# A change to a kernel

A Trainium2 kernel in raw Bass. Each change is traced through the code before it is run; then its result is given, and at the end why.

## The inputs

From the reference program:

~~~python
D_MODEL = 1024
BATCH = 1
SEQ = 4096
DEPTH = 1
DEC_BATCH = 1
DEC_SEQ = 64
PAST_LEN = 4096
CHUNK = 64
RET_HEADS = 4
RET_DK = D_MODEL // 8
RET_DV = D_MODEL // 8
RET_WIDTH = RET_HEADS * RET_DV
ATT_HEAD_DIM = 64
ATT_Q_HEADS = (D_MODEL // 2) // ATT_HEAD_DIM
ATT_KV_HEADS = 2
ATT_GROUP = ATT_Q_HEADS // ATT_KV_HEADS
ATT_WIDTH = ATT_Q_HEADS * ATT_HEAD_DIM
WINDOW = 128
MIX_WIDTH = RET_WIDTH + ATT_WIDTH
IN_WIDTH = (2 * RET_HEADS * RET_DK + RET_HEADS * RET_DV + RET_WIDTH
            + ATT_WIDTH + 2 * ATT_KV_HEADS * ATT_HEAD_DIM + ATT_WIDTH)
ROPE_BASE = 10000.0
NORM_EPS = 1e-6
GN_EPS = 1e-5
kernel_name = "hymba_retention_swa_sink_stream_step"
_drawn_inputs = setup_inputs
def setup_inputs(seed: int = 0) -> dict:
    key = jax.random.key(seed)
    ks = jax.random.split(key, 16)
    f = jnp.float32
    D = D_MODEL
    x_prompt = jax.random.normal(ks[0], (BATCH, SEQ, D), f)
    x_sample = jax.random.normal(ks[1], (DEC_BATCH, DEC_SEQ, D), f)
    c_prompt = jax.random.normal(ks[2], (BATCH, D), f)
    c_sample = jax.random.normal(ks[3], (DEC_BATCH, D), f)
    state_ret = 0.5 * jax.random.normal(ks[4], (DEPTH, DEC_BATCH, RET_HEADS, RET_DK, RET_DV), f)
    cache_k = jax.random.normal(ks[5], (DEPTH, DEC_BATCH, WINDOW, ATT_KV_HEADS, ATT_HEAD_DIM), f)
    cache_v = jax.random.normal(ks[6], (DEPTH, DEC_BATCH, WINDOW, ATT_KV_HEADS, ATT_HEAD_DIM), f)
    norm_g = 1.0 + 0.02 * jax.random.normal(ks[7], (DEPTH, D), f)
    w_ada = 0.5 * jax.random.normal(ks[8], (DEPTH, D, 3 * D), f) * D ** -0.5
    b_ada = 0.01 * jax.random.normal(ks[9], (DEPTH, 3 * D), f)
    w_in = jax.random.normal(ks[10], (DEPTH, D, IN_WIDTH), f) * D ** -0.5
    sink = 0.5 * jax.random.normal(ks[11], (DEPTH, ATT_Q_HEADS), f)
    w_out = jax.random.normal(ks[12], (DEPTH, MIX_WIDTH, D), f) * MIX_WIDTH ** -0.5
    final_g = 1.0 + 0.02 * jax.random.normal(ks[13], (D,), f)
    return {"x_prompt": x_prompt, "x_sample": x_sample, "c_prompt": c_prompt, "c_sample": c_sample,
            "state_ret": state_ret, "cache_k": cache_k, "cache_v": cache_v,
            "norm_g": norm_g, "w_ada": w_ada, "b_ada": b_ada, "w_in": w_in, "sink": sink,
            "w_out": w_out, "final_g": final_g}
def setup_inputs(seed=0):
    import zlib
    import numpy as np
    out = dict(_drawn_inputs(seed))
    spreads = {}
    factors = {'sink': 38.765, 'final_g': 7.524}
    for name, (base, spread) in spreads.items():
        noise = np.random.default_rng([zlib.crc32(name.encode()), seed]).standard_normal(out[name].shape)
        drawn = base * np.exp(spread * noise) if base else spread * noise
        out[name] = __import__('jax').numpy.asarray(drawn.astype(out[name].dtype))
    for name, factor in factors.items():
        out[name] = (out[name] * factor).astype(out[name].dtype)
    return out
~~~

## The kernel

This version passes the check below. Parts that the changes do not touch are left out, as marked.

~~~python
import itertools
from contextlib import ExitStack
import concourse.bass as bass
from concourse import mybir
F32 = mybir.dt.float32
F32R = mybir.dt.float32r
ALU = mybir.AluOpType
ACT = mybir.ActivationFunctionType
P = 128
D = 1024
KC = D // P
SEQ = 4096
NT = SEQ // P
SAMPLE = NT
# ... lines 15 to 28 left out
def build_program(nc, x_prompt, x_sample, c_prompt, c_sample, state_ret, cache_k, cache_v, norm_g, w_ada,
# ... lines 30 to 34 left out
    with ctx:
        def sb(name, shape, dt=F32, where=ctx):
            return where.enter_context(nc.sbuf_tensor(name, shape, dt))
        def sem(name):
            return ctx.enter_context(nc.semaphore(name))
        wh = sb("wh", [P, 4, KC, COLS], F32R)
        wl = sb("wl", [P, 4, KC, COLS], F32R)
        hf = sb("hf", [P, KC, P])
        hh0 = sb("hh0", [P, KC, P], F32R)
# ... lines 44 to 61 left out
        stage4 = sb("stage4", [P, 2048], F32, opening)
        opening.close()
        hh1 = sb("hh1", [P, KC, P], F32R, phase_a)
        hl1 = sb("hl1", [P, KC, P], F32R, phase_a)
# ... lines 66 to 93 left out
        c_wide = k_t[:, 0:KC * 32].rearrange("p (k c) -> p k c", k=KC)
        bias_rows = sb("bias_rows", [P, COLS], F32, phase_a)
        phase_a.close()
        wkvh = sb("wkvh", [P, KC, KV], F32R)
        wkvl = sb("wkvl", [P, KC, KV], F32R)
# ... lines 99 to 114 left out
        yh = sb("yh", [P, KC, P], F32R)
        yl = sb("yl", [P, KC, P], F32R)
# ... lines 117 to 132 left out
        hf_flat = hf[:, 0:4, :].rearrange("p k r -> p (k r)")
        hhs, hls = [hh0, hh1], [hl0, hl1]
        stages = [stage01[:, 0], stage01[:, 1], stage23[:, 0], stage23[:, 1], stage4[:, :]]
        bank = [ctx.enter_context(nc.psum_tensor(f"bank{i}", [P, COLS], F32)) for i in range(8)]
        za0, za1, xb0, xb1, qs_b, ky_b, out_b, upd_b = bank
        swap = xb1
        x_banks = (xb0, xb1), (out_b, upd_b)
        qv_b, kg_b, out0_b, out1_b = bank[0:4]
# ... lines 141 to 147 stand in the diff
        w_hi_done, w_lo_done, gate_rows, gate_stored, b_rows_loaded = (
            sem(n) for n in ("w_hi_done", "w_lo_done", "gate_rows", "gate_stored", "b_rows_loaded"))
        x_loaded, rope_loaded, h_stored, yr_stored = (sem(n) for n in ("x_loaded", "rope_loaded", "h_stored", "yr_stored"))
        ssq_done, rstd_mean, rstd_done, xn_done, x_transposed, h_done, hi_done, lo_done = (
            sem(n) for n in ("ssq_done", "rstd_mean", "rstd_done", "xn_done", "x_transposed", "h_done", "hi_done", "lo_done"))
        za_ready = sem("za_ready")
        zq_read, q_done, qt_done, zk_read, k_done, k_transposed, kt_done = (
            sem(n) for n in ("zq_read", "q_done", "qt_done", "zk_read", "k_done", "k_transposed", "kt_done"))
        q_mul, k_mul = sem("q_mul"), sem("k_mul")
        vdec_done, v_done, rg_tanh, rg_done, s_ready, st_done, out_ready, upd_ready, state_done = (
            sem(n) for n in ("vdec_done", "v_done", "rg_tanh", "rg_done", "s_ready", "st_done", "out_ready",
                             "upd_ready", "state_done"))
        gn_stat_done, gn_mv_done, gn_var_done, gn_rstd_done, gn_done, yr_done = (
            sem(n) for n in ("gn_stat_done", "gn_mv_done", "gn_var_done", "gn_rstd_done", "gn_done", "yr_done"))
        state_out, wide_set = sem("state_out"), sem("wide_set")
        rows_cleared, h_front, hi_front, lo_front = sem("rows_cleared"), sem("h_front"), sem("hi_front"), sem("lo_front")
        fixed_loaded, out_tab_loaded, last_yr_loaded, hb_loaded, yr_loaded, cache_loaded, newer_loaded, older_v_loaded, kv_out = (
            sem(n) for n in ("fixed_loaded", "out_tab_loaded", "last_yr_loaded", "hb_loaded", "yr_loaded", "cache_loaded", "newer_loaded",
                             "older_v_loaded", "kv_out"))
        xb_loaded = [sem(f"xb{u}_loaded") for u in range(2)]
        y_stored = [sem(f"y{u}_stored") for u in range(2)]
        b_set, b_split, bh_hi, zb_ready = (sem(n) for n in ("b_set", "b_split", "bh_hi", "zb_ready"))
        kv_done, aq_done, qk_turned, qk_hi, qk_lo, v_shifted, old_turned = (
            sem(n) for n in ("kv_done", "aq_done", "qk_turned", "qk_hi", "qk_lo", "v_shifted", "old_turned"))
        aqk_stored, aqk_loaded, g_stored, g_loaded = (
            sem(n) for n in ("aqk_stored", "aqk_loaded", "g_stored", "g_loaded"))
        p_stored = [sem(f"p{half}_stored") for half in range(2)]
        p_loaded = [sem(f"p{half}_loaded") for half in range(2)]
        sb_ready, max_done, bias_done, sarg_done, exp_done, pt_done, pv_ready = (
            sem(n) for n in ("sb_ready", "max_done", "bias_done", "sarg_done", "exp_done", "pt_done", "pv_ready"))
        ag_tanh, ag_done, den_done, rden_done, gate_scaled, gate_turned, ya_done, ya_hi, ya_lo = (
            sem(n) for n in ("ag_tanh", "ag_done", "den_done", "rden_done", "gate_scaled", "gate_turned", "ya_done",
                             "ya_hi", "ya_lo"))
        yr_turned, first_masked = sem("yr_turned"), sem("first_masked")
        q_stored, q_loaded, q_turned = sem("q_stored"), sem("q_loaded"), sem("q_turned")
        k_stored, k_loaded = sem("k_stored"), sem("k_loaded")
        xn_stored, xp_loaded, x_turned = sem("xn_stored"), sem("xp_loaded"), sem("x_turned")
        yr_hi, yr_split, o0_ready, o1_ready, o0_read, o1_read, x0_added, x1_added = (
            sem(n) for n in ("yr_hi", "yr_split", "o0_ready", "o1_ready", "o0_read", "o1_read", "x0_added", "x1_added"))
        fsq0_done, fsq_done, fsum_done, fmean_done, frstd_done, fin_done = (
            sem(n) for n in ("fsq0_done", "fsq_done", "fsum_done", "fmean_done", "frstd_done", "fin_done"))
        block = ctx.enter_context(nc.Block())
        def wait(eng, s, value):
            if not (isinstance(value, int) and value <= 0):
                eng.wait_ge(s, value)
        def phase_a_over(eng):
            eng.wait_ge(yr_done, SAMPLE + 1)
            eng.wait_ge(yr_stored, 16 * (SAMPLE + 1))
            eng.wait_ge(state_out, 32)
# ... lines 197 to 201 left out
        w_ada_k = w_ada.rearrange("(p k) n -> p k n", k=KC)
        pieces = [("ada", w_ada_k[:, k, 0:2 * D]) for k in range(KC)]
# ... lines 204 to 214 left out
        for n in range(len(pieces)):
            s = n % 4 if n < N_EARLY else n % 2
            if KC + 4 <= n < KC + 8:
                s = (4, 0, 1, 2)[n - KC - 4]
# ... lines 219 to 222 left out
        split_no = {n: i for i, n in enumerate(split_pieces)}
        ada_no = {n: i for i, n in enumerate(n for n, p in enumerate(pieces) if p[0] in ("ada", "gate"))}
        def stage_view(n):
            ap = stages[slot_of[n]]
            if pieces[n][0] == "ada":
                return ap
            width = {"w": COLS, "gate": D, "kv": KV}[pieces[n][0]]
            return ap.rearrange("p (k n) -> p k n", n=width)
# ... lines 231 to 237 stand in the diff
            before = [m for m in range(n) if slot_of[m] == slot_of[n]]
            if before:
                wait_piece_used(eng, before[-1])
            if isinstance(pieces[n][1], list):
                for g, src in enumerate(pieces[n][1]):
                    eng.dma_start(stage_view(n)[g * HD:(g + 1) * HD], src).then_inc(stage_loaded[slot_of[n]], 16)
            else:
                eng.dma_start(stage_view(n), pieces[n][1]).then_inc(stage_loaded[slot_of[n]], 16)
        def arrived(eng, n):
            eng.wait_ge(stage_loaded[slot_of[n]], 16 * turn_of[n])
        def part_of(n, low):
            if pieces[n][0] == "kv":
                return (wkvl if low else wkvh)[:, :, :]
            g, k = pieces[n][2:]
            return (wl if low else wh)[:, g, k:k + 4, :]
        def free_of_phase_a(eng, n):
            if n > N_EARLY:
                eng.wait_ge(za_ready, 4 * SAMPLE + pieces[n][2] + 1)
        def split_hi(act, n):
            arrived(act, n)
            free_of_phase_a(act, n)
# ... lines 259 to 271 stand in the diff
            for t in range(2 * lead):
                slot(t // 2, t % 2)
            with eng.Fori(lead, NT // 2 - 1) as i:
# ... lines 275 to 284 left out
        def h_of(i, t):
            return (yh, yl) if static(i) and t == 1 else (hh0, hl0)
        def y_of(i, t):
            return (hh0, hl0) if static(i) and t == SAMPLE else (yh, yl)
# ... lines 289 to 299 left out
        def weighed(i, t, c):
            second = kg_b if static(i) and (t == 0 or t >= NT - 1) else out0_b
# ... lines 302 to 304 left out
        def ag_bank(i, t):
            return (out0_b, out1_b)[t] if static(i) and t <= 1 else kg_b
        def static(i):
            return isinstance(i, int)
# ... lines 309 to 311 left out
        def _(sp):
            for c, src in enumerate((c_prompt, c_sample)):
                sp.dma_start(c_in[:, c, :], src.rearrange("b (p k) -> (b p) k", k=KC)).then_inc(c_loaded, 16)
# ... lines 315 to 325 left out
            for n in range(4, FIRST_W + 2):
# ... lines 327 to 329 left out
            for n in range(FIRST_W + 2, FIRST_W + 4):
                load_piece(sp, n)
            sp.wait_ge(h_done, 1)
            sp.wait_ge(h_front, 1)
            sp.dma_start(h_dram[0], hf[:, :, :].rearrange("p k r -> p (k r)")).then_inc(h_stored, 16)
# ... lines 335 to 337 left out
            for n in range(FIRST_W + 4, FIRST_GATE):
                load_piece(sp, n)
            sp.dma_start(decay[:, :], decay_tab).then_inc(decay_loaded, 16)
# ... lines 341 to 345 left out
            def slot(i, u):
                t = 2 * i + u
                if static(i) and t == SAMPLE:
# ... lines 349 to 352 left out
                    sp.dma_start(hf[:, :, :].rearrange("p k r -> p (k r)"), h_dram[0]).then_inc(hb_loaded, 16)
# ... lines 354 to 373 left out
                if not static(i) or t + 1 <= SAMPLE:
                    wait(sp, h_done, t + 2)
                    sp.dma_start(h_dram[t + 1], hf[:, :, :].rearrange("p k r -> p (k r)")).then_inc(h_stored, 16)
                    wait(sp, zk_read, t + 1)
                    sp.dma_start(rope[:, :], rope_tab[t + 1]).then_inc(rope_loaded, 16)
                if static(i) and t == SAMPLE + 1:
                    sp.wait_ge(b_split, 1)
                    sp.dma_start(hf[:, :, :].rearrange("p k r -> p (k r)"), h_dram[1]).then_inc(hb_loaded, 16)
# ... lines 382 to 390 left out
                if static(i) and t < 4:
                    load_piece(sp, FIRST_GATE + t)
# ... lines 393 to 419 left out
            def aqk_out(i, u):
                t = 2 * i + u
                wait(sp, kv_done, t + 1)
# ... lines 423 to 426 left out
                if static(i) and t in (NT - 1, SAMPLE):
                    k_new, v_new = (k_prompt, v_prompt) if t == NT - 1 else (k_sample, v_sample)
                    sp.dma_start(k_new.rearrange("p (b c) -> p b c", b=4), key_rows(slice(0, P))).then_inc(kv_out, 16)
                    sp.dma_start(v_new, v_rows[u][:, :]).then_inc(kv_out, 16)
            def aqk_in(i, u):
                t = 2 * i + u
                wait(sp, aqk_stored, 4 * 16 * (t + 1))
                if static(i) and t in (NT - 1, SAMPLE):
                    sp.wait_ge(kv_out, 32 * (t - NT + 2))
                sp.dma_start(aqk_row[:, :, :].rearrange("p b n -> p (b n)"), aqk_dram[t]).then_inc(aqk_loaded, 16)
# ... lines 437 to 445 left out
            aqk_in(0, 0)
# ... lines 447 to 450 left out
            def slot_b(i, u):
# ... lines 452 to 456 left out
                if not static(i) or 1 <= t < SAMPLE:
                    wait(sp, b_split, t + 1)
                    sp.dma_start(hf[:, :, :].rearrange("p k r -> p (k r)"), h_dram[t + 1]).then_inc(hb_loaded, 16)
                if static(i) and t == SAMPLE:
                    sp.wait_ge(qk_turned, t)
                    sp.dma_start(key_rows(slice(0, HALF)), cache_k[HALF:P, :].rearrange("p (b c) -> p b c", b=4)
# ... lines 463 to 465 left out
                if static(i) and t == SAMPLE + 1:
                    sp.wait_ge(pv_ready, t - 1)
                    for again in range(2):
# ... lines 469 to 479 stand in the diff
                if mid:
                    p_back(*prev, 1)
                    wait(sp, gate_scaled, t)
                    store_blocks(g_dram[t - 1], a_gates[1 - u][:, :].rearrange("p (b n) -> p b n", b=4), g_stored)
                if front and not starting:
                    aqk_in(i, u)
# ... lines 486 to 522 left out
        def _(pool):
# ... lines 524 to 530 left out
            def prep(i, u):
                t = 2 * i + u
                wait(pool, ssq_done, t + 1)
                nc.gpsimd.tensor_tensor(meansq, ssq[:, 0:1], norm_eps, ALU.add).then_inc(rstd_mean, 1)
                wait(pool, rstd_mean, t + 1)
                wait(pool, xn_done, t)
# ... lines 537 to 543 stand in the diff
                    wait(pool, gn_done, t - 1)
                    nc.gpsimd.tensor_tensor(gn_var, gn_mv[:, :, 1], gn_eps, ALU.add).then_inc(gn_var_done, 1)
                    wait(pool, gn_var_done, t)
                    nc.gpsimd.tensor_tensor(gn_rstd, gn_var, neg_half[:, 0:4], ALU.pow).then_inc(gn_rstd_done, 1)
                if static(i) and t == NT - 2:
                    pool.wait_ge(xn_done, NT)
# ... lines 550 to 560 stand in the diff
                nc.gpsimd.tensor_tensor(ak[:, 0, :], zero.to_broadcast([P, P]), zero.to_broadcast([P, P]), ALU.add)
            nc.gpsimd.memset(v_prev[:, :], 0.0).then_inc(b_set, 1)
            def slot_b(i, u):
# ... lines 564 to 581 left out
        def _(act):
# ... lines 583 to 591 left out
            def modulate(i, u, sample=False, chunks=range(KC)):
# ... lines 593 to 600 left out
                if sample:
                    nc.scalar.activation(hf[:, :, 0:HALF], heads(xn[:, :], KC)[:, :, 0:HALF], ACT.Copy)
                for k in chunks:
# ... lines 604 to 608 left out
                    last = nc.scalar.activation(hf[:, k, lo:P], src, ACT.Identity, bias=h_shift[:, k, c:c + 1],
                                                scale=h_scale[:, k, c:c + 1])
                last.then_inc(h_done, 1)
            def split_hb(i, u):
# ... lines 613 to 620 left out
                nc.scalar.activation(h_of(i, t)[0][:, :, :], hf[:, :, :], ACT.Copy).then_inc(bh_hi, 1)
            def slot(i, u):
                t = 2 * i + u
                front = not static(i) or t <= SAMPLE
                back = not static(i) or t >= 1
                nxt = (i + (u + 1) // 2, (u + 1) % 2)
                if not static(i) or t + 1 <= SAMPLE:
                    if not (static(i) and t == 0):
                        square(*nxt)
                    if static(i) and t == 0:
# ... lines 631 to 636 stand in the diff
                    for n in range(B_Q, B_OUT):
                        split_hi(act, n)
                if front:
                    wait(act, vdec_done, t + 1)
                    wait(act, out_ready, t)
                    nc.scalar.activation(v_row[:, :], za0[:, :], ACT.Copy).then_inc(v_done, 1)
# ... lines 643 to 646 left out
                if front:
                    if pe_turns(i, t):
                        wait(act, k_transposed, 2 if t else 1)
                        wait(act, s_ready, t)
                        nc.scalar.activation(k_t[:, :], ky_b[:, :], ACT.Copy).then_inc(kt_done, 1)
                    wait(act, za_ready, 4 * t + 4)
                    wait(act, yr_done, t)
                    nc.scalar.activation(r_gate[:, :], za1[:, :], ACT.Tanh, scale=0.5).then_inc(rg_tanh, 1)
            square(0, 0)
# ... lines 656 to 661 stand in the diff
                split_hi(act, n)
            phase_tiles(act, slot, SAMPLE + 1, lead=3)
# ... lines 664 to 685 left out
            def kv_rows_out(i, u):
# ... lines 687 to 691 left out
                rows = slice(HALF if static(i) and t == SAMPLE else 0, P)
                nc.scalar.activation(key_rows(rows), kg_b[rows, 0:P].rearrange("p (b c) -> p b c", b=4), ACT.Copy)
                nc.scalar.activation(v_of(i, u)[rows, :], kg_b[rows, P:2 * P], ACT.Copy).then_inc(kv_done, 1)
            def aq_rows_out(i, u):
                t = 2 * i + u
                wait(act, zb_ready, 3 * t + 2)
                for g in range(2):
                    last = nc.scalar.activation(aqk_row[:, 2 * g:2 * g + 2, 0:P].rearrange("p e (j c) -> p e j c", j=4),
                                                by_blocks(qv_b[:, g * KV:(g + 1) * KV]), ACT.Copy)
                last.then_inc(aq_done, 1)
            def gate_tanh(i, u):
# ... lines 703 to 705 left out
                for g in range(2):
                    cols = slice(g * KV, (g + 1) * KV)
                    last = nc.scalar.activation(blocked(a_gates[u][:, cols]), by_blocks(ag_bank(i, t)[:, cols]), ACT.Tanh, scale=0.5)
                last.then_inc(ag_tanh, 1)
            def gated_hi(i, t):
# ... lines 711 to 714 left out
                nc.scalar.activation(y_of(i, t - 2)[0][:, 4:8, :].rearrange("p j (i r) -> p j i r", i=4),
                                     g_t[:, :, :, :].rearrange("p i j r -> p j i r"), ACT.Copy).then_inc(ya_hi, 1)
            def queries_hi(i, u):
# ... lines 718 to 720 left out
                for half in range(2):
                    nc.scalar.activation(pair_of(aq_h, half), queries_f(half), ACT.Copy)
                if static(i) and t == SAMPLE:
                    act.wait_ge(old_turned, 1)
                    nc.scalar.activation(ak_h[:, 0, :], old_keys_t, ACT.Copy)
                nc.scalar.activation(key_slots(ak_h, u).rearrange("p s (i r) -> p s i r", i=4),
                                     aqk_f[:, :, 4, :].unsqueeze(1).to_broadcast([P, 1 + u, 4, 32]),
                                     ACT.Copy).then_inc(qk_hi, 1)
# ... lines 729 to 744 left out
            def slot_b(i, u):
# ... lines 746 to 748 left out
                back = not static(i) or 2 <= t <= SAMPLE + 2
# ... lines 750 to 766 left out
                elif not static(i) or t >= 3:
                    squares_of_row()
                if back:
# ... lines 770 to 772 left out
                elif mid:
# ... lines 774 to 792 left out
        def _(dve):
# ... lines 794 to 809 left out
                V.transpose(xn[:, :], xp[:, :]).then_inc(x_turned, 1)
            def split_h(i, u):
# ... lines 812 to 818 stand in the diff
                t = 2 * i + u
                wait(dve, bh_hi, t + 1)
                V.tensor_tensor(h_of(i, t)[1][:, :, :], hf[:, :, :], h_of(i, t)[0][:, :, :].bitcast(F32),
                                ALU.subtract).then_inc(b_split, 1)
# ... lines 823 to 836 left out
            def slot(i, u):
                t = 2 * i + u
                front = not static(i) or t <= SAMPLE
                back = not static(i) or t >= 1
                nxt = (i + (u + 1) // 2, (u + 1) % 2)
                more = not static(i) or t + 1 <= SAMPLE
# ... lines 843 to 846 left out
                if more and not (static(i) and t == 0):
                    normalise(*nxt)
                if back:
                    wait(dve, s_ready, t)
                    wait(dve, out_ready, t - 1)
                    if static(i) and t == 1:
                        dve.wait_ge(decay_loaded, 16)
# ... lines 854 to 865 left out
                if static(i) and t == 0:
                    for n in range(FIRST_W + 4, FIRST_W + 6):
                        split_lo(dve, n)
                if back:
# ... lines 870 to 878 left out
                    for h in range(RH):
                        cols = slice(h * DK, (h + 1) * DK)
# ... lines 881 to 885 left out
                if more and not (static(i) and t == 0):
                    turn_x(*nxt)
                if back:
                    wait(dve, gn_rstd_done, t)
                    wait(dve, yr_stored, 16 * (t - 1))
                    for h in range(RH):
                        cols = slice(h * DK, (h + 1) * DK)
                        last = V.tensor_scalar(r_out[:, cols], out_b[:, cols], gn_mv[:, h, 0:1], gn_rstd[:, h:h + 1],
                                               ALU.subtract, ALU.mult)
# ... lines 895 to 898 left out
                if front:
# ... lines 900 to 903 left out
                    if static(i) and t == 0:
                        split_lo(dve, FIRST_W + 6)
                        dve.wait_ge(tab_loaded, 32)
# ... lines 907 to 912 stand in the diff
                    else:
                        wait(dve, q_loaded, 4 * 16 * t)
                        V.transpose(q_t[:, :], q_row[:, :]).then_inc(q_turned, 1)
                        wait(dve, q_turned, t + 1)
# ... lines 917 to 923 stand in the diff
                    for h in range(RH):
                        V.tensor_scalar(state_s[:, h * DK:(h + 1) * DK], state_s[:, h * DK:(h + 1) * DK],
# ... lines 926 to 937 left out
                if static(i) and t == 4:
                    dve.wait_ge(ada_used, KC + 4)
                    dve.wait_ge(b_rows_loaded, 64)
                    for j in range(4):
                        rows = slice(32 * j, 32 * j + 2)
# ... lines 943 to 945 left out
            dve.wait_ge(ada_used, KC)
# ... lines 947 to 963 left out
            for k in range(KC // 2):
                last = V.tensor_scalar(hf[:, k, :], xb0[:, k * P:(k + 1) * P], h_scale[:, k, 0:1],
                                       h_shift[:, k, 0:1], ALU.mult, ALU.add)
            last.then_inc(h_front, 1)
            front = slice(0, KC // 2)
            dve.wait_ge(h_front, 1)
            V.tensor_copy(hh0[:, front, :], hf[:, front, :]).then_inc(hi_front, 1)
# ... lines 971 to 978 stand in the diff
                split_lo(dve, n)
            normalise(0, 1)
            for n in range(FIRST_W + 2, FIRST_W + 4):
# ... lines 982 to 984 left out
            def row_max(i, u, half):
                t = 2 * i + u
                n = 2 * t + half + 1
                wait(dve, sb_ready, n)
                wait(dve, sarg_done, n - 1)
                for g in range(2):
                    if static(i) and t == 0:
                        for outside in (slice(0, P), slice(3 * HALF, 4 * HALF)):
                            V.tensor_scalar(s_banks[2 * half + g][:, outside], s_banks[2 * half + g][:, outside], 0.0, MASKED,
                                            ALU.mult, ALU.add).then_inc(first_masked, 1)
                        dve.wait_ge(first_masked, 4 * half + 2 * g + 2)
                    m = 4 * half + 2 * g
                    last = V.tensor_reduce(s_max[:, m:m + 2], s_banks[2 * half + g][:, 0:6 * HALF].rearrange("p (c k) -> p c k", c=2),
                                           mybir.AxisListType.X, ALU.max)
                last.then_inc(max_done, 1)
                hs = slice(4 * half, 4 * half + 4)
                wait(dve, max_done, n)
                wait(dve, exp_done, n - 2)
                V.scalar_tensor_tensor(s_bias[:, hs], s_max[:, hs], -SCORE_SCALE, neg_sink[:, hs], ALU.mult,
                                       ALU.min).then_inc(bias_done, 1)
                wait(dve, bias_done, n)
                V.tensor_tensor(sink_arg[:, hs], s_bias[:, hs], neg_sink[:, hs], ALU.subtract).then_inc(sarg_done, 1)
# ... lines 1007 to 1012 left out
            def split_yr(i, u):
                t = 2 * i + u
                last_one = static(i) and t == SAMPLE
                if last_one:
                    dve.wait_ge(last_yr_loaded, 4 * 16)
                    dve.wait_ge(yr_split, t)
# ... lines 1019 to 1021 left out
                turned = hf[:, 4:8, :] if static(i) and t == NT - 1 else yr_f
                V.transpose(turned[:, :, :].rearrange("p k r -> p (k r)"),
                            hf_flat if last_one else yr_in[:, :]).then_inc(yr_turned, 1)
                if static(i) and t == NT - 1:
                    row_max(i + 1, 0, 0)
                    row_max(i + 1, 0, 1)
                wait(dve, yr_turned, t + 1)
                y_hi, y_lo = y_of(i, t)
# ... lines 1030 to 1035 left out
                V.tensor_tensor(y_lo[:, 0:4, :], turned[:, :, :], y_hi[:, 0:4, :].bitcast(F32), ALU.subtract).then_inc(yr_split, 1)
# ... lines 1037 to 1044 left out
            def gated_lo(i, t):
                wait(dve, ya_hi, t - 1)
                wait(dve, o1_ready, t - 2)
                y_hi, y_lo = y_of(i, t - 2)
                V.tensor_tensor(y_lo[:, 4:8, :].rearrange("p j (i r) -> p j i r", i=4), ya,
                                y_hi[:, 4:8, :].rearrange("p j (i r) -> p j i r", i=4).bitcast(F32),
                                ALU.subtract).then_inc(ya_lo, 1)
# ... lines 1052 to 1075 left out
            def turn_queries(t):
                wait(dve, aqk_loaded, 16 * (t + 1))
                wait(dve, qk_hi, t)
                wait(dve, qk_lo, t)
                V.transpose(aqk_f[:, :, :, :].rearrange("p i j r -> p (i j r)"),
                            aqk_row[:, :, :].rearrange("p b n -> p (b n)")).then_inc(qk_turned, 1)
            def queries_lo(i, u):
                t = 2 * i + u
                wait(dve, qk_hi, t + 1)
                for half in range(2):
                    V.tensor_tensor(pair_of(aq_l, half), queries_f(half), pair_of(aq_h, half).bitcast(F32), ALU.subtract)
                if static(i) and t == SAMPLE:
                    dve.wait_ge(old_turned, 1)
                    V.tensor_tensor(ak_l[:, 0, :], old_keys_t, ak_h[:, 0, :].bitcast(F32), ALU.subtract)
                V.tensor_tensor(key_slots(ak_l, u).rearrange("p s (i r) -> p s i r", i=4),
                                aqk_f[:, :, 4, :].unsqueeze(1).to_broadcast([P, 1 + u, 4, 32]),
                                key_slots(ak_h, u).rearrange("p s (i r) -> p s i r", i=4).bitcast(F32),
                                ALU.subtract).then_inc(qk_lo, 1)
# ... lines 1094 to 1098 left out
            def first_out(i, u):
# ... lines 1100 to 1103 left out
                wait(dve, yr_split, t - 1)
                V.tensor_tensor(o_part, out0_b[:, :], out_gate[:, 0:COLS], ALU.mult).then_inc(o0_read, 1)
                wait(dve, xb_loaded[u], 16 * i)
                wait(dve, o0_read, t - 1)
                V.tensor_tensor(xr[:, 0:COLS], xr[:, 0:COLS], o_part, ALU.add).then_inc(x0_added, 1)
            def second_out(i, u):
                t = 2 * i + u
                xr = xts[u]
                wait(dve, o1_ready, t - 1)
                wait(dve, x0_added, t - 1)
                V.tensor_tensor(o_part, out1_b[:, :], out_gate[:, COLS:D], ALU.mult).then_inc(o1_read, 1)
                wait(dve, o1_read, t - 1)
                V.tensor_tensor(xr[:, COLS:D], xr[:, COLS:D], o_part, ALU.add).then_inc(x1_added, 1)
            def first_tiles():
# ... lines 1118 to 1126 left out
                row_max(0, 0, 0)
                row_max(0, 0, 1)
                split_yr(0, 0)
                turn_queries(1)
                scale_gate(1, 1)
                queries_lo(0, 1)
# ... lines 1133 to 1152 stand in the diff
                front = not static(i) or t <= SAMPLE
                mid = not static(i) or 1 <= t <= SAMPLE + 1
                back = not static(i) or 2 <= t <= SAMPLE + 2
# ... lines 1156 to 1161 left out
                if back:
                    gated(i, t)
                if mid and not (static(i) and t == SAMPLE + 1):
                    row_max(*prev, 0)
                    row_max(*prev, 1)
                if back:
# ... lines 1168 to 1173 left out
                if back and not (static(i) and t - 2 >= NT - 1):
# ... lines 1175 to 1193 left out
                if front:
                    turn_queries(t)
                    queries_lo(i, u)
                if back:
# ... lines 1198 to 1204 left out
                    second_out(i, u)
# ... lines 1206 to 1209 left out
        def _(pe):
            mm = nc.tensor.matmul
            def dense(out, xh, xl, weights, part=(0, 1, 2), chunks=range(KC), first=True, last=True):
                w_hi, w_lo = weights
                passes = [(xh, w_hi), (xh, w_lo), (xl, w_hi)]
                for n in part:
                    a, b = passes[n]
                    for k in chunks:
                        ins = mm(out, a[:, k, :], b[:, k, :], start=first and n == part[0] and k == chunks[0],
                                 stop=last and n == part[-1] and k == chunks[-1])
                return ins
            def group(g):
                return wh[:, g], wl[:, g]
            def transpose_x(t):
                pe.wait_ge(xn_done, t + 1)
                for k in range(KC):
# ... lines 1226 to 1230 left out
            for k in range(KC):
# ... lines 1232 to 1234 left out
                for j in range(4):
                    last = mm(out_b[32 * j:32 * j + 32, :], c_wide[:, k, :], stages[slot_of[k]][:, j * COLS:(j + 1) * COLS],
                              start=k == 0, stop=k == KC - 1, tile_position=(0, 32 * j))
# ... lines 1238 to 1242 left out
            def dense_first(out, g):
                if g == 0:
                    pe.wait_ge(w_hi_done, 1)
                    pe.wait_ge(hi_front, 1)
                    dense(out, hh0, hl0, group(0), part=(0,), chunks=range(4), last=False)
                    pe.wait_ge(lo_front, 1)
                    dense(out, hh0, hl0, group(0), part=(2,), chunks=range(4), first=False, last=False)
                    pe.wait_ge(w_hi_done, 2)
                    pe.wait_ge(hi_done, 1)
                    dense(out, hh0, hl0, group(0), part=(0,), chunks=range(4, 8), first=False, last=False)
# ... lines 1253 to 1266 stand in the diff
                wait(pe, b_split, t + 1)
# ... lines 1268 to 1275 stand in the diff
            def slot(i, u):
                t = 2 * i + u
                front = not static(i) or t <= SAMPLE
                back = not static(i) or t >= 1
                first = static(i) and t == 0
                h_hi, h_lo = hhs[u], hls[u]
                if front:
                    if first:
                        dense_first(za0[:, :], 0).then_inc(za_ready, 1)
                    else:
                        wait(pe, lo_done, t + 1)
                        wait(pe, v_done, t)
                        dense(za0[:, :], h_hi, h_lo, group(0)).then_inc(za_ready, 1)
                if back:
# ... lines 1290 to 1292 left out
                    for h in range(RH):
                        c = slice(h * DK, (h + 1) * DK)
# ... lines 1295 to 1298 left out
                    for h in range(RH):
                        c = slice(h * DK, (h + 1) * DK)
# ... lines 1301 to 1304 left out
                    for h in range(RH):
                        c = slice(h * DK, (h + 1) * DK)
# ... lines 1307 to 1310 left out
                if static(i) and t == SAMPLE + 1:
                    dense_kv(0, 0)
                    pe.wait_ge(w_lo_done, split_no[B_GATE - 1] + 1)
                    pe.wait_ge(v_done, SAMPLE + 1)
                    dense(qv_b[:, :], hh0, hl0, group(0)).then_inc(zb_ready, 1)
                    pe.wait_ge(w_lo_done, split_no[B_OUT - 1] + 1)
                    dense(ag_bank(0, 0)[:, :], hh0, hl0, group(1)).then_inc(zb_ready, 1)
                if first:
                    transpose_x(1)
                if front:
# ... lines 1321 to 1323 left out
                    else:
                        dense(za1[:, :], h_hi, h_lo, group(1)).then_inc(za_ready, 1)
                    if pe_turns(i, t):
                        wait(pe, q_done, t + 1)
                        wait(pe, st_done, t)
                        for h in range(RH):
                            c = slice(h * DK, (h + 1) * DK)
# ... lines 1331 to 1335 left out
                    else:
                        dense(za0[:, :], h_hi, h_lo, group(2)).then_inc(za_ready, 1)
                if front:
                    wait(pe, zk_read, t + 1)
                    early, late = ((0, 2), (1,)) if first else ((0, 1), (2,))
                    if first:
                        pe.wait_ge(w_hi_done, 8)
                    dense(za1[:, :], h_hi, h_lo, group(3), part=early, last=False)
                    if pe_turns(i, t):
                        wait(pe, k_done, t + 1)
                        for h in range(RH):
                            c = slice(h * DK, (h + 1) * DK)
                            last = nc.tensor.transpose(ky_b[:, c], k_row[:, c], ident[:, :])
# ... lines 1349 to 1355 stand in the diff
                        n = FIRST_GATE + s
                        arrived(pe, n)
                        for kk in range(2):
                            for j in range(4):
                                last = mm(xb0[32 * j:32 * j + 2, 0:KV], c_silu[:, 2 * s + kk, :],
                                          stage_view(n)[:, kk, j * KV:(j + 1) * KV], start=s == 0 and kk == 0,
# ... lines 1362 to 1364 left out
            def scores(i, u):
                t = 2 * i + u
                if static(i) and t == 0:
                    pe.wait_ge(b_set, 2)
                wait(pe, qk_hi, t + 1)
                wait(pe, qk_lo, t + 1)
                for half in range(2):
                    wait(pe, exp_done, 2 * (t - 1) + half + 1)
                    for c in range(2):
                        for n, (q, k) in enumerate(((aq_h, ak_h), (aq_h, ak_l), (aq_l, ak_h))):
                            for g in range(2):
                                rows = slice(g * HD, (g + 1) * HD)
                                last = mm(s_banks[2 * half + g][:, c * 3 * HALF:(c + 1) * 3 * HALF],
                                          q[rows, 2 * half + c, :],
                                          window(k, rows, u, c), start=n == 0, stop=n == 2, tile_position=(g * HD, 0))
                    last.then_inc(sb_ready, 1)
            def weigh(i, u):
# ... lines 1382 to 1387 left out
                wait(pe, kv_done, t + 1)
                wait(pe, ag_done, SAMPLE + 1 if static(i) and t == NT - 1 else t + 1)
                wait(pe, o0_read, t)
# ... lines 1391 to 1393 left out
                for c in range(2):
                    v = newer if c else v_prev
                    for g in range(2):
                        cols = slice(g * HD, (g + 1) * HD)
                        mm(weighed(i, t, c)[cols, :], v[:, cols], p_t[:, :, g, 2 * c, :], start=True, stop=False,
                           tile_position=(0, g * HD))
                for g in range(2):
                    cols = slice(g * HD, (g + 1) * HD)
                    for c in range(2):
                        rows = slice(c * HALF, (c + 1) * HALF)
# ... lines 1404 to 1407 left out
            def first_tiles():
                dense_kv(0, 1)
                pe.wait_ge(aq_done, 1)
                dense(qv_b[:, :], *h_of(0, 1), group(0)).then_inc(zb_ready, 1)
                dense(ag_bank(0, 1)[:, :], *h_of(0, 1), group(1)).then_inc(zb_ready, 1)
                scores(0, 0)
# ... lines 1414 to 1425 stand in the diff
                weigh(0, 0)
                pe.wait_ge(ya_done, 1)
                dense(kg_b[:, :], *h_of(1, 2), group(1)).then_inc(zb_ready, 1)
                pe.wait_ge(ya_hi, 1)
                pe.wait_ge(ya_lo, 1)
                dense(out0_b[:, :], *y, group(2), chunks=range(4, 8), first=False).then_inc(o0_ready, 1)
                dense(out1_b[:, :], *y, group(3), chunks=range(4, 8), first=False).then_inc(o1_ready, 1)
                dense_kv(1, 1)
                weigh(0, 1)
            def slot_b(i, u):
# ... lines 1436 to 1438 left out
                back = not static(i) or 2 <= t <= SAMPLE + 2
# ... lines 1440 to 1444 left out
                if mid and not (static(i) and t == SAMPLE + 1):
                    scores(*prev)
                if front:
# ... lines 1448 to 1451 left out
                    dense(qv_b[:, :], *h_of(i, t), group(0)).then_inc(zb_ready, 1)
                    wait(pe, kv_done, t + 1)
                    dense(kg_b[:, :], *h_of(i, t), group(1)).then_inc(zb_ready, 1)
                if back:
                    y = y_of(i, t - 2)
                    wait(pe, yr_split, t - 1)
                    if not (static(i) and t > SAMPLE):
                        wait(pe, ya_hi, t - 1)
                        wait(pe, ya_lo, t - 1)
                        wait(pe, o0_read, t - 2)
                        dense(out0_b[:, :], *y, group(2)).then_inc(o0_ready, 1)
                        wait(pe, o1_read, t - 2)
                        if static(i) and t == SAMPLE:
                            dense(out1_b[:, :], *y, group(3), part=(0, 1), last=False)
                            scores(i, u)
                            dense(out1_b[:, :], *y, group(3), part=(2,), first=False).then_inc(o1_ready, 1)
# ... lines 1468 to 1475 stand in the diff
                        wait(pe, ya_lo, t - 1)
                        dense(out0_b[:, :], *y, group(2), chunks=range(4, 8), first=False).then_inc(o0_ready, 1)
                        dense(out1_b[:, :], *y, group(3), chunks=range(4, 8), first=False).then_inc(o1_ready, 1)
                if mid:
# ... lines 1480 to 1485 stand in the diff
    import numpy as np
    f = np.float32
# ... lines 1488 to 1532 left out
~~~

## The check

Each version is built for the chip and then run in the instruction-level simulator with its race detector on. The run must end, and the outputs must be finite and agree with the reference within bounds. A version can fail by a data race, a semaphore race, a deadlock, NaN or inf, wrong values, a read of memory that it has not written, or a refusal by the build. The simulator fills memory that was never written with NaN and refuses most reads of bytes that still belong to an earlier tile. The race detector takes semaphore waits and drains, with what follows from them, as order. Queue order serves between TensorE's matmuls and transposes, except in the row-tile case below; on another engine it does not order a compute instruction's write after an earlier compute instruction's read, whatever the distance. It also counts as data races, when nothing orders them, two engines on one PSUM bank and 32-partition quadrant, reads included; two matmuls from different row tiles of one tiling mode into one bank and quadrant; and two Pool instructions in which different Q7 cores both read or both write the same 16 partitions, the cores being counted from each operand's start partition. A wait on an engine's compute instruction covers its earlier compute instructions. Most reads of SBUF or PSUM bytes last written under another tensor's name are refused, padding included.

## Change 1, to the kernel above

~~~diff
--- before.py
+++ after.py
@@ -141,7 +141,7 @@
         s_banks = bank[4:8]
         c_loaded, mod_loaded, tab_loaded, state_loaded = (sem(n) for n in ("c_loaded", "mod_loaded", "tab_loaded", "state_loaded"))
         stage_loaded = [sem(f"stage{n}_loaded") for n in range(5)]
-        w_rest_done, decay_loaded = sem("w_rest_done"), sem("decay_loaded")
+        decay_loaded = sem("decay_loaded")
         c_tanh, c_ready, const_set, ada_used, mod_rows_out, mod_transposed, mod_ready = (
             sem(n) for n in ("c_tanh", "c_ready", "const_set", "ada_used", "mod_rows_out",
                              "mod_transposed", "mod_ready"))
@@ -231,7 +231,6 @@
         def wait_piece_used(eng, n):
             if n in split_no:
                 eng.wait_ge(w_lo_done, split_no[n] + 1)
-                eng.wait_ge(w_rest_done, min(split_no[n] + 1, 8))
             else:
                 eng.wait_ge(ada_used, ada_no[n] + 1)
         def load_piece(eng, n):
@@ -259,13 +258,8 @@
             nc.scalar.activation(part_of(n, False), stage_view(n), ACT.Copy).then_inc(w_hi_done, 1)
         def split_lo(dve, n):
             dve.wait_ge(w_hi_done, split_no[n] + 1)
-            own = slice(0, 3) if n < FIRST_GATE else slice(None)
-            nc.vector.tensor_tensor(part_of(n, True)[:, own, :], stage_view(n)[:, own, :], part_of(n, False)[:, own, :].bitcast(F32),
+            nc.vector.tensor_tensor(part_of(n, True), stage_view(n), part_of(n, False).bitcast(F32),
                                     ALU.subtract).then_inc(w_lo_done, 1)
-        def split_rest(pool, n):
-            pool.wait_ge(w_hi_done, split_no[n] + 1)
-            nc.gpsimd.tensor_tensor(part_of(n, True)[:, 3:4, :], stage_view(n)[:, 3:4, :], part_of(n, False)[:, 3:4, :].bitcast(F32),
-                                    ALU.subtract).then_inc(w_rest_done, 1)
         FIRST_W, FIRST_GATE = KC, KC + 8
         B_KV, B_Q, B_GATE, B_OUT, B_OUT_LATE = N_EARLY, N_EARLY + 1, N_EARLY + 3, N_EARLY + 5, N_EARLY + 7
         def phase_tiles(eng, slot, last, lead=1):
@@ -469,11 +463,14 @@
                         sp.dma_start(v_prev[HALF * again:HALF * (again + 1), :], cache_v[0:HALF, :]).then_inc(older_v_loaded, 16)
                 if starting:
                     aqk_out(i, u)
-                    aqk_in(i, u)
+                    if t == 1:
+                        aqk_in(i, u)
                 if mid:
                     for half in range(2):
                         wait(sp, exp_done, 2 * (t - 1) + half + 1)
                         store_blocks(p_dram[2 * (t - 1) + half], p_in[:, half], p_stored[half])
+                    if starting and t == 2:
+                        aqk_in(i, u)
                     p_back(*prev, 0)
                 if front and not starting:
                     aqk_out(i, u)
@@ -537,7 +534,7 @@
                 nc.gpsimd.tensor_tensor(rstd, meansq, neg_half[:, 0:1], ALU.pow).then_inc(rstd_done, 1)
             def slot(i, u):
                 t = 2 * i + u
-                if not static(i) or 1 <= t < SAMPLE:
+                if not static(i) or t + 1 <= SAMPLE:
                     prep(i + (u + 1) // 2, (u + 1) % 2)
                 if not static(i) or t >= 1:
                     wait(pool, gn_mv_done, t)
@@ -550,11 +547,6 @@
                     nc.gpsimd.memset(xt0[0:HALF, :], 0.0).then_inc(b_set, 1)
             pool.wait_ge(const_set, 2)
             prep(0, 0)
-            for n in range(FIRST_W, FIRST_W + 2):
-                split_rest(pool, n)
-            prep(0, 1)
-            for n in range(FIRST_W + 2, FIRST_GATE):
-                split_rest(pool, n)
             phase_tiles(pool, slot, SAMPLE + 1, lead=3)
             pool.wait_ge(out_ready, SAMPLE + 1)
             for ak in (ak_h, ak_l):
@@ -631,6 +623,9 @@
                         for n in range(FIRST_W + 4, FIRST_GATE):
                             split_hi(act, n)
                     modulate(*nxt, sample=static(i) and t + 1 == SAMPLE)
+                    if static(i) and t == 0:
+                        act.wait_ge(h_done, 2)
+                        nc.scalar.activation(hh1[:, :, :], hf[:, :, :], ACT.Copy).then_inc(hi_done, 1)
                 if static(i) and t == NT - 2:
                     split_hi(act, B_KV)
                 if static(i) and t == SAMPLE:
@@ -656,6 +651,8 @@
             split_hi(act, FIRST_W)
             act.wait_ge(mod_ready, 1)
             modulate(0, 0, chunks=range(KC // 2, KC))
+            act.wait_ge(h_done, 1)
+            nc.scalar.activation(hh0[:, KC // 2:KC, :], hf[:, KC // 2:KC, :], ACT.Copy).then_inc(hi_done, 1)
             split_hi(act, FIRST_W + 1)
             square(0, 1)
             for n in range(FIRST_W + 2, FIRST_W + 4):
@@ -812,7 +809,8 @@
                 t = 2 * i + u
                 wait(dve, h_done, t + 1)
                 wait(dve, za_ready, 4 * (t - 1))
-                V.tensor_copy(hhs[u][:, :, :], hf[:, :, :]).then_inc(hi_done, 1)
+                if not (static(i) and t == 1):
+                    V.tensor_copy(hhs[u][:, :, :], hf[:, :, :]).then_inc(hi_done, 1)
                 wait(dve, hi_done, t + 1)
                 V.tensor_tensor(hls[u][:, :, :], hf[:, :, :], hhs[u][:, :, :].bitcast(F32), ALU.subtract).then_inc(lo_done, 1)
             def split_hb(i, u):
@@ -907,6 +905,8 @@
                         decayed_values(0)
                         split_lo(dve, FIRST_W + 7)
                     wait(dve, out_ready, t)
+                    if static(i) and t == 0:
+                        split_h(0, 1)
                     if pe_turns(i, t):
                         wait(dve, q_turned, t + 1)
                         V.tensor_tensor(q_t[:, :], qs_b[:, :], qdec[:, :], ALU.mult).then_inc(qt_done, 1)
@@ -917,7 +917,7 @@
                         V.tensor_tensor(q_t[:, :], q_t[:, :], qdec[:, :], ALU.mult).then_inc(qt_done, 1)
                 if static(i) and t == NT - 2:
                     split_lo(dve, B_KV)
-                if more:
+                if more and not (static(i) and t == 0):
                     split_h(*nxt)
                 if static(i) and t == 0:
                     dve.wait_ge(state_loaded, 16)
@@ -971,8 +971,6 @@
             dve.wait_ge(hi_front, 1)
             V.tensor_tensor(hl0[:, front, :], hf[:, front, :], hh0[:, front, :].bitcast(F32), ALU.subtract).then_inc(lo_front, 1)
             back = slice(KC // 2, KC)
-            dve.wait_ge(h_done, 1)
-            V.tensor_copy(hh0[:, back, :], hf[:, back, :]).then_inc(hi_done, 1)
             dve.wait_ge(hi_done, 1)
             V.tensor_tensor(hl0[:, back, :], hf[:, back, :], hh0[:, back, :].bitcast(F32), ALU.subtract).then_inc(lo_done, 1)
             for n in range(FIRST_W, FIRST_W + 2):
@@ -1133,20 +1131,20 @@
                 turn_p(0, 0, 0)
                 row_max(0, 1, 0)
                 turn_p(0, 0, 1)
+                row_max(0, 1, 1)
                 turn_gate(1, 1)
-                row_max(0, 1, 1)
                 gated(1, 2)
                 gated_lo(1, 2)
-                turn_queries(2)
                 scale_gate(2, 0)
                 gate_of(1, 0)
+                turn_queries(2)
                 split_hb(1, 1)
-                queries_lo(1, 0)
                 dve.wait_ge(out_tab_loaded, 32)
                 first_out(1, 0)
-                second_out(1, 0)
                 turn_p(0, 1, 0)
                 turn_p(0, 1, 1)
+                queries_lo(1, 0)
+                second_out(1, 0)
                 turn_gate(2, 0)
             def slot_b(i, u):
                 t = 2 * i + u
@@ -1253,14 +1251,12 @@
                     pe.wait_ge(lo_done, 1)
                     dense(out, hh0, hl0, group(0), part=(2,), chunks=range(4, 8), first=False, last=False)
                     pe.wait_ge(w_lo_done, 2)
-                    pe.wait_ge(w_rest_done, 2)
                     return dense(out, hh0, hl0, group(0), part=(1,), first=False)
                 pe.wait_ge(w_hi_done, 2 * g + 2)
                 dense(out, hh0, hl0, group(g), part=(0,), last=False)
                 pe.wait_ge(lo_done, 1)
                 dense(out, hh0, hl0, group(g), part=(2,), first=False, last=False)
                 pe.wait_ge(w_lo_done, 2 * g + 2)
-                pe.wait_ge(w_rest_done, 2 * g + 2)
                 return dense(out, hh0, hl0, group(g), part=(1,), first=False)
             def dense_kv(i, u):
                 t = 2 * i + u
@@ -1268,8 +1264,8 @@
                 if static(i) and t == 0:
                     pe.wait_ge(w_lo_done, split_no[B_KV] + 1)
                     pe.wait_ge(rg_done, SAMPLE + 1)
-                elif static(i) and t == 2:
-                    pe.wait_ge(kv_done, 2)
+                elif static(i) and t in (1, 2):
+                    pe.wait_ge(kv_done, t)
                 else:
                     wait(pe, ag_done, t)
                 dense(kg_b[:, 0:KV], *h_of(i, t), (wkvh, wkvl)).then_inc(zb_ready, 1)
@@ -1349,7 +1345,6 @@
                         last.then_inc(k_transposed, 1)
                     if first:
                         pe.wait_ge(w_lo_done, 8)
-                        pe.wait_ge(w_rest_done, 8)
                     dense(za1[:, :], h_hi, h_lo, group(3), part=late, first=False).then_inc(za_ready, 1)
                 if static(i) and t == 4:
                     for s in range(4):
@@ -1414,12 +1409,12 @@
                 dense_kv(1, 0)
                 pe.wait_ge(aq_done, 2)
                 dense(qv_b[:, :], *h_of(1, 2), group(0)).then_inc(zb_ready, 1)
-                scores(0, 1)
                 y = y_of(1, 0)
                 pe.wait_ge(w_lo_done, len(split_pieces))
                 pe.wait_ge(yr_split, 1)
                 pe.wait_ge(ag_done, 2)
                 dense(out0_b[:, :], *y, group(2), chunks=range(4), last=False)
+                scores(0, 1)
                 dense(out1_b[:, :], *y, group(3), chunks=range(4), last=False)
                 pe.wait_ge(aq_done, 3)
                 pe.wait_ge(kv_done, 3)
@@ -1468,8 +1463,9 @@
                         else:
                             dense(out1_b[:, :], *y, group(3)).then_inc(o1_ready, 1)
                     else:
-                        wait(pe, o0_read, t - 2)
-                        dense(out0_b[:, :], *y, group(2), chunks=range(4), last=False)
+                        if t == SAMPLE + 1:
+                            pe.wait_ge(o0_read, t - 2)
+                            dense(out0_b[:, :], *y, group(2), chunks=range(4), last=False)
                         wait(pe, o1_read, t - 2)
                         dense(out1_b[:, :], *y, group(3), chunks=range(4), last=False)
                         wait(pe, ya_hi, t - 1)
@@ -1480,6 +1476,9 @@
                     wait(pe, aq_done, t + 1 if front else t)
                     if not front:
                         wait(pe, ya_done, t - 1)
+                        pe.wait_ge(yr_split, SAMPLE + 1)
+                        pe.wait_ge(o0_read, SAMPLE)
+                        dense(out0_b[:, :], *y_of(i, SAMPLE), group(2), chunks=range(4), last=False)
                     weigh(*prev)
             phase_tiles(pe, slot_b, SAMPLE + 2, lead=2)
 def tables():
~~~

### Trace

1. Diff in order.
   - `w_rest_done` goes, with its waits in `wait_piece_used`, `dense_first` and PE `slot`.
   - `split_lo` covers whole pieces; Pool's `split_rest` goes.
   - SP in the first phase-B tiles: `aqk_in` for t=2 moves behind the `p_stored` stores.
   - Pool: `prep(0, 1)` moves into `slot` at t=0.
   - ACT: two added copies, the back half of `hh0` and the whole of `hh1`, each with `hi_done`.
   - DVE: those two copies go; `split_h(0, 1)` moves ahead of the q product; the first-tile order changes.
   - PE: `dense_kv` at t=1 waits `kv_done`; `scores(0, 1)` moves behind a dense into `out0_b`; the last tile's first `out0_b` half moves one slot earlier.

2. Does `split_lo` still cover everything? `part_of(n, True)` is `wl[:, g, k:k+4, :]`, and the stage view has 2048/512 = 4 chunks. The old split was chunks 0..2 on DVE and chunk 3 on Pool. One DVE instruction now writes all four, so `w_lo_done` alone describes both the written `wl` and the end of the stage reads. The gate at `min(..., 8)` has no remaining producer or waiter in the printed lines.

3. Pool preps: prologue `prep(0, 0)`, then slot t=0 calls `prep(0, 1)`, t=1 calls `prep(1, 0)`, up to t=31 calling prep for 32. Each tile is prepped once. `wait(pool, ssq_done, 2)` is met by ACT's `square(0, 1)` before its phase loop.

4. Can different increments meet a `hi_done` wait? Increment 1 is ACT's `hh0` back copy. Increment 2 is ACT's `hh1` copy, later on the same engine after `h_done` 2. Increment 3 is DVE at t=2, behind DVE's own wait for `hi_done` 2. The sequence is ordered.

5. `hh0` back half on ACT: it reads `hf` chunks 4..7 after `act.wait_ge(h_done, 1)`, so the earlier activation has landed. DVE waits `hi_done` 1 before subtracting. PE's first pass over chunks 4..7 also waits `hi_done` 1. The fp32r output is a copy, legal for ScalarE in SBUF. The waits that `modulate(0, 1)` makes before rewriting `hf` are in left-out lines.

6. `hh1` on ACT: which bytes are these? `stage4` is `[P, 2048]` F32, 8192 bytes, in `opening`. Directly after it comes `opening.close()`, then `hh1` (8·128·4 = 4096 bytes) and `hl1` (4096 bytes). Together they are exactly the 8192 bytes of `stage4`. If `stage4` is the only tensor in `opening`, `hh1` is `stage4[:, 0:1024]`. Lines 44 to 61 could place others there; this is not printed.

7. Who uses `stage4`, and when? `s = (4, 0, 1, 2)[n - KC - 4]` gives slot 4 to n = KC+4 = FIRST_W+4. Its readers are `split_hi` on ACT and `split_lo` on DVE, the fifth `w_lo_done`. DVE reads it in slot t=0: `for n in range(FIRST_W + 4, FIRST_W + 6): split_lo(dve, n)`.

8. Before the change DVE itself wrote `hh1` in `split_h(0, 1)`, after `decayed_values(0)`. The value projection is group 2, whose `dense_first` waits `w_lo_done` 6. If `decayed_values` waits for that `za0` result, as its place suggests, every reader of `stage4` was finished. That explains how the overlay was safe, even with Pool reading chunk 3.

9. What holds ACT back now? Its order in slot 0 is `split_hi` for FIRST_W+4..+7, `modulate(0, 1)`, `act.wait_ge(h_done, 2)`, write `hh1`. The `h_done` wait is on ACT's own increment.
   - `split_hi(+5)` needs stage 0 reloaded after piece 8: `w_lo_done` 1. `+6` needs `w_lo_done` 2, and `+7` needs 3. None needs 5.
   - `modulate(0, 1)` reads the transposed x. PE's `transpose_x(1)` follows only `dense_first(za0, 0)`, thus `w_lo_done` 2 and `xn_done` 2.
   - If it waits `lo_done` 1 or `h_stored` 16 for `hf`, both stand before DVE's fifth split.
   - `wait(act, vdec_done, 1)`, which would carry group 2, comes after the `hh1` copy.

10. So on the printed lines nothing orders DVE's read of `stage4` by `split_lo(dve, FIRST_W + 4)` before ACT's write of `hh1`. The Trainium skill's architecture page states that engines run in parallel and synchronise only through semaphores. Under the overlay of step 6 this is a write after an unordered read, and DVE could also subtract h values instead of weights.

11. `hl1` is still written by DVE, at the new place after `decayed_values(0)` and `split_lo(+7)`; its protection is as in step 8.

12. `split_h(0, 1)` ahead of `q_turned`: it needs `h_done` 2 and `hi_done` 2, both from ACT before ACT's wait for `vdec_done`. DVE has already done the decayed values. No cycle appears.

13. SP order at t=2: `exp_done` 3 and 4 now precede `aqk_in(1, 0)`. DVE issues `row_max(0, 1, 1)` before `turn_queries(2)`, so its side does not close a cycle. ACT's order of the exps and `queries_hi(1, 0)` is left out; this cannot be settled.

14. PE: `scores(0, 1)` uses banks 4..7, the open `out0_b` group bank 2; no `has_written` clash. `dense_kv(0, 1)` waits `kv_done` 1, enough since gates of t=0 and 1 sit in `out0_b` and `out1_b`, not `kg_b`.

15. Tail at t=33: `yr_split` 33 and `o0_read` 32. `first_out` for t=33 makes `o0_read` 32 after PE's `o0_ready` in that slot. `weigh` for t=32 uses `kg_b` as its second bank, not `out0_b`. The place of `split_yr` for t=32 on DVE is left out. At t=34 `out0_b` chunks 0..3 are not repeated, and chunks 4..7 follow with `first=False`: consistent.

16. Weighing: the strongest fault is the unordered `hh1` write over `stage4`, dependent on the allocation order in left-out lines but supported by the exact 8192-byte match. It is met in the first tile, before the phase-B questions. The forecast is a data race, with moderate confidence; a pass would need `hh1` to lie off `stage4`, or an unseen wait in `modulate`.

Verdict before the run: it fails with a data race (chance of passing: 39 in 100).

### Result

The version failed with a data race.

~~~text
RaceCondition: Single-core race (core 0)
WRITE(hh1) without proper synchronization with prior op READ(stage4) which is DVE instruction #27, but this WRITE is only synchronized with DVE instructions through #22.
Prior Instruction I-2318 : DVE TensorTensor wait:S[w_hi_done]>=5 out=[dt.float32r@wl_set+8192:[[16384, 128], [1, 2048]]] in=[dt.float32@stage4_set:[[2048, 128], [1, 2048]], dt.float32@wh_set+8192:[[16384, 128], [1, 2048]]] op=AluOpType.subtract  update:S[w_lo_done]++1
Current Instruction I-1464 : ACT Activation wait:S[h_done]>=2 out=[dt.float32r@hh1_set:[[1024, 128], [1, 1024]]] in=[dt.float32@hf_set:[[1024, 128], [1, 1024]], 0, 1, 0] func=ActivationFunctionType.Copy  update:S[hi_done]++1
~~~

## Trying a fix

Steps 9 and 10 found it: ACT's `hh1` write, waiting only `h_done` 2, overwrites `stage4` while DVE #27, the fifth split (`w_hi_done` 5), may still read; #22 is all it knows. ACT must first wait for that split's `w_lo_done`, keeping the copy on ACT.

~~~diff
--- before.py
+++ after.py
@@ -626,4 +626,5 @@
                     if static(i) and t == 0:
                         act.wait_ge(h_done, 2)
+                        act.wait_ge(w_lo_done, split_no[FIRST_W + 4] + 1)
                         nc.scalar.activation(hh1[:, :, :], hf[:, :, :], ACT.Copy).then_inc(hi_done, 1)
                 if static(i) and t == NT - 2:
~~~

`w_lo_done` 5 covers DVE's read and, through its `w_hi_done` 5 wait, ACT's own read of `stage4`. A cycle is unlikely: the fifth split needs `split_hi` outputs issued before this copy, and DVE reaches `decayed_values(0)` before ACT passes `vdec_done`. The remaining risk is a second fault hidden by the first, mostly in the reordered first phase-B tiles and the moved `out0_b` half at the tail, whose neighbours are partly left out. Chance of passing: 77 in 100.

The patched version passed the check.

The run confirms that waiting for `w_lo_done` 5 cures the race; the patched version was not run on a chip. It gives up some overlap: ACT's `hh1` copy can no longer run beside DVE's fifth split, nor beside the DVE instructions just before it. The other steps of the change stay, with no hunk proven by itself. The forecast's order of `decayed_values(0)` and `vdec_done` rests partly on left-out lines. The printed lines show no second place to mend.

## Why change 1 failed

The deciding rule is the Trainium skill's statement that engines run in parallel and are ordered only by semaphores; the checker applies it. Before the change DVE wrote `hh1` itself after `decayed_values(0)`, likely behind the group 2 product, whose `dense_first` also waited for Pool's quarter. On a chip, if ACT ran first, up to half of that piece's low weights would be computed from h values, since `hh1` is half the size of `stage4` (not run).

The trace in hindsight. The forecast was right and by the real cause. Steps 6, 7, 9 and 10 decided it, and they hold.

Step 6 rested on the unprinted contents of `opening`, and steps 8 and 9 on the left-out waits of `decayed_values` and `modulate`; the message settles the overlay and the missing order, while step 8's account of the earlier version stays likely only. Steps 13 and 15 left doubts about the order of `queries_hi` and `split_yr`; the patched version keeps those lines and passes, so the check finds no fault there.

To carry over. When a write moves to another engine, check whether its buffer shares bytes with an earlier one, as after a closed scope here, and list every earlier read or write of those bytes that the former engine's place or waits had covered. Off TensorE, the new engine's write must be ordered after each of them, by its own wait or by a chain of others, or, for that engine's own earlier instructions, by an explicit drain.
